# A change to a kernel

A Trainium2 kernel in raw Bass. Each change is traced through the code before it is run; then its result is given, and at the end why.

## The inputs

From the reference program:

~~~python
D_MODEL = 1024
BATCH = 1
SEQ = 256
DEPTH = 1
N_HEADS = 8
QK_NOPE_DIM = 64
QK_ROPE_DIM = 32
V_HEAD_DIM = 64
Q_LORA_RANK = 256
KV_LORA_RANK = 256
ROPE_THETA = 10000.0
ATTN_WIDTH = N_HEADS * V_HEAD_DIM
Q_BLOCK = 128
FOURIER_GROUPS = 8
FOURIER_GROUP_DIM = 64
FOURIER_WIDTH = FOURIER_GROUPS * FOURIER_GROUP_DIM
N_BRANCHES = 2
N_EXPERT_GROUPS = 4
EXPERTS_PER_GROUP = 8
N_EXPERTS = N_EXPERT_GROUPS * EXPERTS_PER_GROUP
TOP_K_INNER = 2
D_EXPERT = 256
N_ADA = 6
EPS = 1e-6
IN_SIZES = (Q_LORA_RANK, KV_LORA_RANK, QK_ROPE_DIM, FOURIER_WIDTH, N_BRANCHES * D_MODEL)
IN_SPLITS = tuple(int(v) for v in np.cumsum(IN_SIZES)[:-1])
IN_COLS = int(sum(IN_SIZES))
DEPTH_2 = 2
GRID_W = 64
CTX_LEN = 256
HEAD_DIM = 64
NA_HEADS = D_MODEL // 2 // HEAD_DIM
NA_WIN_ROWS = 8
NA_WIN_COLS = 16
DIFF_HEAD_DIM = 64
DIFF_V_DIM = 2 * DIFF_HEAD_DIM
DIFF_HEADS = D_MODEL // 2 // DIFF_V_DIM
NA_WIDTH = NA_HEADS * HEAD_DIM
DIFF_QK_WIDTH = DIFF_HEADS * 2 * DIFF_HEAD_DIM
N_MOD = 9
def setup_inputs(seed=0):
    out = dict(first_inputs(seed))
    for name, value in second_inputs(seed + 1).items():
        if name != "x":
            out[name + "_2"] = value
    return out
def setup_inputs(seed=0):
    import zlib
    import numpy as np
    out = dict(_drawn_inputs(seed))
    spreads = {}
    factors = {'g_norm_mix': 8.0,
     'g_q_lat': 8.0,
     'g_kv_lat': 8.0,
     'b_gates': 8.0,
     'g_norm_ffn': 2.821,
     'b_router_group': 6.133,
     'b_router_expert': 8.0,
     'na_rpb_2': 6.134}
    for name, (base, spread) in spreads.items():
        noise = np.random.default_rng([zlib.crc32(name.encode()), seed]).standard_normal(out[name].shape)
        drawn = base * np.exp(spread * noise) if base else spread * noise
        out[name] = __import__('jax').numpy.asarray(drawn.astype(out[name].dtype))
    for name, factor in factors.items():
        out[name] = (out[name] * factor).astype(out[name].dtype)
    return out
~~~

## The kernel

This version passes the check below. Parts that the changes do not touch are left out, as marked.

~~~python
import concourse.bass as bass
from concourse import mybir
from contextlib import ExitStack
import numpy as np
P = 128
D = 1024
KD = D // P
S = 256
TB = S // P
EPS = 1e-6
H1, NOPE, ROPE, VD = 8, 64, 32, 64
QKD = NOPE + ROPE
# ... lines 13 to 15 left out
NEXP = NG * NE8
FU = 256
D_FF = 2816
FF_UNITS = D_FF // FU
NA_H, DF_H, HD = 8, 4, 64
NKT = 2 * TB
GRID = 64
LAM_INIT = 0.2
NEG = -1e30
PAGE = 2048
SLOTS = 3
UNIT_PAGES = 3
MSLOTS = 2
ADA, FIN, MOD0, MOD1 = 0, 48, 64, 136
NMOD = 208
_o = 0
VCOL = {}
for _n, _w in (("g_mix", 8), ("g_ffn", 8), ("g_fin1", 8), ("norm_g", 48), ("g_fin2", 8), ("b_gates", 16),
               ("conv_w", 24), ("g_q", 2), ("g_kv", 2), ("c", 24), ("subln", 1)):
    VCOL[_n] = _o
    _o += _w
NVEC = _o
# ... lines 38 to 44 left out
    _n += _c
# ... lines 46 to 57 stand in the diff
    ctx = ExitStack()
    with ctx:
        def sb(name, shape, dt=f32):
            return ctx.enter_context(nc.sbuf_tensor(name, shape, dt))
        sems = {}
        def sem(name):
            if name not in sems:
                sems[name] = ctx.enter_context(nc.semaphore(name))
            return sems[name]
# ... lines 67 to 71 left out
        HT = sb("HT", [P, KD, S])
        CT = sb("CT", [P, KD, S])
# ... lines 74 to 81 left out
        MODT = sb("MODT", [P, NMOD, 2])
        MB = sb("MB", [P, NMOD, 2])
        V = sb("V", [P, NVEC])
        CA = sb("CA", [P, KD, 3])
# ... lines 86 to 105 left out
        LAMT = sb("LAMT", [P, 8])
# ... lines 107 to 118 left out
        POSI = reg(4096, S, parts=QKD).bitcast(i32)
        ANG = reg(4352, 2, S, parts=QKD)
# ... lines 121 to 127 left out
        CSA = reg(10496, 2, S, parts=QKD)
# ... lines 129 to 134 left out
        KA = reg(1024, 4, 2 * S)
# ... lines 136 to 147 left out
        PS = [ctx.enter_context(nc.psum_tensor(f"bank{b}", [P, 512], f32)) for b in range(8)]
        ACC, GU, MODB, MISC = (0, 1, 2, 3), (4, 5), 6, 7
# ... lines 150 to 155 left out
        s_modp = sem("mod_product")
        s_tile = sem("tile_done")
        s_fa = sem("act_read_tile")
        s_fd = sem("dve_read_tile")
        s_modev = sem("mod_taken")
        s_hid = sem("hid_done")
        s_hx = sem("hid_step")
        s_mx = sem("mod_step")
        s_silu = sem("silu_done")
        s_sq = sem("norm_squares")
# ... lines 166 to 168 left out
        tiles, order = {}, []
        freed = {"act": 0, "dve": 0}
        done = [0]
        def tile(name, n, banks, reader, page=None, own=None, free=None):
            for i in range(n):
                if own is not None:
                    ready = own
                elif page is None:
                    done[0] += 1
                    ready = (s_tile, done[0])
                else:
                    ready = (s_page, (page(i) if callable(page) else page + i) + 1)
                if free is not None:
                    rel = free(i)
                else:
                    freed[reader] += 1
                    rel = ({"act": s_fa, "dve": s_fd}[reader], freed[reader])
                b = banks[i % len(banks)]
                tiles[name, i] = (b, ready, rel)
                order.append((name, i))
        PA = PAGE_AT
# ... lines 190 to 216 left out
        tile("wout", 4, (0, 1), "dve", PA["wout"])
# ... lines 218 to 236 stand in the diff
                tile(f"sa{a}", 1, ((0, 1)[a % 2],), None, free=lambda i, a=a: (sem("exp2"), a + 1))
# ... lines 238 to 273 left out
        prev_free, last = {}, {}
        for key in order:
            b, _, rel = tiles[key]
# ... lines 277 to 280 left out
        def opened(pe, name, i=0):
            if prev_free[name, i] is not None:
                pe.wait_ge(*prev_free[name, i])
            return bank(name, i)
        def filled(eng, name, i=0):
            eng.wait_ge(*tiles[name, i][1])
            return bank(name, i)
        OPERANDS = {"y": (YH, YL), "yc": (YCH, YCL)}
# ... lines 289 to 296 stand in the diff
            (HT, "y", "norm_g", 16, MOD0 + 56, MOD0 + 48, 0),
# ... lines 298 to 303 left out
        SPLITS = [sum(1 for x in NORMS[:n] if x[1] in OPERANDS) for n in range(len(NORMS) + 1)]
# ... lines 305 to 326 stand in the diff
        def _(sp):
            def page(p, i=0):
                if p >= SLOTS:
                    sp.wait_ge(s_lo, i * 2 * UNIT_PAGES + (p + 1 - SLOTS))
                sp.dma_start(raw[:, p % SLOTS, :], pages[i * 2 * UNIT_PAGES + p]).then_inc(slot[p % SLOTS], 16)
            def mod_page(m, i=0):
# ... lines 333 to 343 stand in the diff
            for p in range(PA["win_g"], PA["moe"]):
                page(p)
                if m < MOD_AT["moe"]:
                    mod_page(m)
# ... lines 348 to 363 stand in the diff
                            page(PA[name] + UNIT_PAGES * u + q, i)
                        if vectors:
                            mod_page(MOD_AT[name] + u, i)
                    units(sp, PASSES[name][6], unit)
        @block.gpsimd
        def _(pool):
            def rest(p, i=0):
                pool.wait_ge(s_hi, i * SLOTS + (p + 1))
                nc.gpsimd.tensor_tensor(WL[:, p % SLOTS, :], raw[:, p % SLOTS, :], WH[:, p % SLOTS, :].bitcast(f32),
                                        ALU.subtract).then_inc(s_lo, 1)
# ... lines 374 to 379 left out
        def _(pe):
# ... lines 381 to 389 left out
            def arrived(p, i=0):
                pe.wait_ge(s_lo, i * 2 * UNIT_PAGES + (p + 1))
# ... lines 392 to 403 stand in the diff
            def norm(n):
                ps = opened(pe, f"ss{n}")
                for k in range(KD):
                    if k % 2 == 0:
                        pe.wait_ge(s_sq, NCH * n + k // 2 + 1)
                    last = mm(ps[:, 0:S], ONES[:], XR[:, k, :], start=(k == 0), stop=(k == KD - 1))
                last.then_inc(s_tile, 1)
            def y_ready(n, k=KD - 1):
                pe.wait_ge(s_y, NCH * SPLITS[n] + k // 2 + 1)
            def linear(p, ps, x, ready=None, k_tiles=KD, wcol=FU, off=0, inc=True):
                w = shaped([a[:, 0:k_tiles * wcol] for a in arrived(p)], "p (k n) -> p k n", k=k_tiles)
                for b in range(2):
                    c = off + b * P
                    for k in range(k_tiles):
                        if ready is not None and b == 0 and k % 2 == 0:
                            ready(k)
                        last = mm3(ps[:, b * S:(b + 1) * S], [a[:, k, c:c + P] for a in w], [a[:, k, :] for a in x],
# ... lines 421 to 434 stand in the diff
                def unit(u, i, vectors):
# ... lines 436 to 439 left out
                    for j in range(2):
                        w = shaped(arrived(p + j, i), "p (k g n) -> p k g n", k=KD, g=2)
                        pe.wait_ge(s_hid, i * 4 + (2 * U + j + 1))
                        for g in range(2):
                            for k in range(KD):
                                last = mm3(PS[GU[j]][:, g * S:(g + 1) * S], [a[:, k, g, :] for a in w],
# ... lines 446 to 452 stand in the diff
                        for b in range(KD):
# ... lines 454 to 460 stand in the diff
                for b in range(8):
# ... lines 462 to 466 left out
            pe.wait_ge(sem("ones"), 1)
# ... lines 468 to 472 left out
            pe.wait_ge(sem("in_small"), 16 * N_SMALL)
# ... lines 474 to 589 left out
            for q in range(4):
                ps = opened(pe, "wout", q)
                linear(PA["wout"] + q, ps, YC,
                       ready=(lambda k: pe.wait_ge(sem("merged"), k // 2 + 1)) if q == 0 else None)
# ... lines 594 to 600 left out
            last.then_inc(s_tile, 1)
            ps = opened(pe, "ct")
            pe.wait_ge(sem("comb"), 1)
            for t in range(TB):
                last = nc.tensor.transpose(ps[0:NEXP, t * P:(t + 1) * P], RW[:, 7, t * NEXP:(t + 1) * NEXP], IDENT[:])
# ... lines 606 to 635 stand in the diff
                        ps = opened(pe, f"{nm}{q}", c)
                        for t in range(TB):
                            for k in range(KD):
# ... lines 639 to 649 stand in the diff
                for kt in range(NKT):
                    last = nc.tensor.transpose(ps[:, kt * P:(kt + 1) * P], src[:, kt * P:(kt + 1) * P], IDENT[:])
                last.then_inc(s_tile, 1)
            for a in range(NA_N + 1):
                if a < NA_N:
# ... lines 655 to 661 stand in the diff
                       start=True, stop=True).then_inc(s_tile, 1)
                if a >= 1:
# ... lines 664 to 666 left out
                    if qb == 1:
# ... lines 668 to 675 left out
                        if h % 2 == 1:
# ... lines 677 to 684 stand in the diff
                ps = opened(pe, "rotb", t)
                for q in range(2):
# ... lines 687 to 693 stand in the diff
                    if a == 0:
                        pe.wait_ge(sem("rope2"), 1)
                    for mp in range(2):
                        o = HD * mp
                        ps = opened(pe, f"sd{2 * a + mp}")
                        mm(ps[:, :], QA[o:o + HD, h, qb * P:(qb + 1) * P], KA[o:o + HD, h, :],
                           start=True, stop=True).then_inc(s_tile, 1)
# ... lines 701 to 711 left out
            for t in range(2):
                ps = opened(pe, "sssub", t)
                pe.wait_ge(sem("sub_sq"), t + 1)
                mm(ps[:, :], ONES[:], XR[:, 2 * t:2 * t + 2, :].rearrange("p a t -> p (a t)"),
                   start=True, stop=True).then_inc(s_tile, 1)
# ... lines 717 to 725 left out
            norm(8)
# ... lines 727 to 739 stand in the diff
                       ready=(lambda k: pe.wait_ge(sem("bv_done"), k // 2 + 1)) if q == 0 else None)
# ... lines 741 to 746 left out
        def _(act):
            f = nc.scalar.activation
            chain = [0]
            def link(ins):
                chain[0] += 1
                ins.then_inc(s_ac, 1)
                act.wait_ge(s_ac, chain[0])
            def free(ins, name, i=0):
# ... lines 755 to 761 stand in the diff
                for c in range(NCH):
# ... lines 763 to 768 stand in the diff
                for c in range(NCH):
# ... lines 770 to 777 left out
            def split(p, i=0):
                if p >= SLOTS:
                    act.wait_ge(s_page, i * 2 * UNIT_PAGES + (p + 1 - SLOTS))
                act.wait_ge(slot[p % SLOTS], i * (2 * UNIT_PAGES // SLOTS * 16) + 16 * (p // SLOTS + 1))
                f(WH[:, p % SLOTS, :], raw[:, p % SLOTS, :], ACT.Copy).then_inc(s_hi, 1)
            at = [0]
            def after(p):
# ... lines 785 to 791 stand in the diff
                    p = p0 + UNIT_PAGES * u
                    for j in range(2):
                        act.wait_ge(s_page, i * 2 * UNIT_PAGES + (p + j + 1))
                        f(SIL[:, j, :], PS[GU[j]][:, 0:S], ACT.Silu).then_inc(s_silu, 1)
                        if p + j + SLOTS < NPAGES:
# ... lines 797 to 808 stand in the diff
                                   (WRT[:], small["wrt"], "in_small"),
                                   (BRT[:], small["brt"].partition_broadcast(P), "in_small"),
                                   (MASK[:], small["mask"], "in_small"),
# ... lines 812 to 828 stand in the diff
            ps = filled(act, "kv")
# ... lines 830 to 833 left out
            act.wait_ge(s_fa, tiles["kv", 0][2][1])
            act.wait_ge(s_y, NCH)
            f(XR[:, 0:4, :], QL, ACT.Square).then_inc(sem("lat_sq"), 1)
            ps = filled(act, "sslat")
# ... lines 838 to 843 stand in the diff
                    j = 2 * q + b
# ... lines 845 to 871 left out
            def residual_chunk(name, page=None):
                def wait(c):
                    act.wait_ge(s_fd, tiles[name, c][2][1])
                    if page is not None and c == 0:
                        after(page)
                return wait
# ... lines 878 to 884 left out
            act.wait_ge(sem("rt_d2"), 1)
# ... lines 886 to 918 stand in the diff
# ... lines 919 to 921 left out
                if a >= 1:
                    b = a - 1
                    ps = filled(act, f"pta{b}")
# ... lines 925 to 931 stand in the diff
# ... lines 932 to 941 left out
            for t in range(2):
                act.wait_ge(s_fd, tiles[f"od{2 * t + 1}", 0][2][1])
# ... lines 944 to 971 left out
        def _(dve):
            v = nc.vector
            chain = [0]
            def link(ins):
                chain[0] += 1
                ins.then_inc(s_dc, 1)
                dve.wait_ge(s_dc, chain[0])
            def free(ins, name, i=0):
                assert tiles[name, i][2][0] == s_fd
                ins.then_inc(s_fd, 1)
            def vec(name, k, n=1):
                return V[:, VCOL[name] + k:VCOL[name] + k + n]
            def two(ps):
                return ps[:, :].rearrange("p (a t) -> p a t", a=2)
            def mod_sum(m, vectors, i=0):
                w = mraw[:, m % 2, :].rearrange("p (k n) -> p k n", k=KD)
                dve.wait_ge(mslot[m % 2], i * 16 + 16 * (m // 2 + 1))
                for k in range(KD):
                    if k:
                        dve.wait_ge(s_mx, i * 2 * (KD - 1) + ((KD - 1) * m + k))
                    for slot_v, vi in enumerate(vectors):
                        out, c = MACC[:, m % 2, slot_v, :], CA[:, k, vi:vi + 1]
                        if k == 0:
                            last = v.tensor_scalar(out, w[:, k, :], c, None, ALU.mult)
                        else:
# ... lines 997 to 1011 stand in the diff
                    dve.wait_ge(s_yf, NCH * n)
                if sc is None:
                    v.tensor_copy(NA_[:], vec(gname, goff, KD)).then_inc(sem("norm_gain"), 1)
# ... lines 1015 to 1019 left out
                dve.wait_ge(*tiles[f"ss{n}", 0][2])
# ... lines 1021 to 1033 left out
            def residual(name, coef):
                dst, col = coef
# ... lines 1036 to 1042 left out
            def modcol(c, vi=0):
                return lambda k: MODT[:, c + k, vi:vi + 1]
# ... lines 1045 to 1051 stand in the diff
                def mask(e):
# ... lines 1053 to 1056 left out
                def unit(u, i, vectors):
                    U = u0 + u
                    for j in range(2):
                        done = [hx0 + steps * (2 * u + j)]
                        def step(ins):
                            done[0] += 1
                            ins.then_inc(s_hx, 1)
                            dve.wait_ge(s_hx, i * 4 * steps + done[0])
                        dve.wait_ge(s_silu, i * 4 + (2 * U + j + 1))
                        hid = SIL[:, j, :]
                        step(v.tensor_tensor(hid, PS[GU[j]][:, S:2 * S], hid, ALU.mult))
                        if routed:
                            step(v.tensor_tensor(hid, PS[MISC][:, 0:S], hid, ALU.mult))
                        step(v.tensor_copy(HH[:, j, :], hid))
                        v.tensor_tensor(HL[:, j, :], hid, HH[:, j, :].bitcast(f32), ALU.subtract).then_inc(s_hid, 1)
                        if routed and j == 1:
# ... lines 1073 to 1079 stand in the diff
            v.memset(ZW[:], 0.0)
            v.memset(SIL[:, 0, :], 0.0).then_inc(s_hid, 1)
# ... lines 1082 to 1093 stand in the diff
            MAGIC = 1.5 * 2.0 ** 23
# ... lines 1095 to 1099 left out
            parts = []
# ... lines 1101 to 1106 left out
            for part in parts:
                link(v.scalar_tensor_tensor(out=ANG, in0=AK, scalar=-part, in1=ANG, op0=ALU.mult, op1=ALU.add))
# ... lines 1109 to 1128 stand in the diff
            for half in range(2):
# ... lines 1130 to 1135 left out
                split(QL[:, k, :], OPERANDS["yc"], k).then_inc(sem("lat_n"), 1)
# ... lines 1137 to 1146 left out
            mod_step(m + 1, (0,))
# ... lines 1148 to 1154 stand in the diff
                ps = bank("rot", t)[0:QKD, 0:w * S].rearrange("p (a t) -> p a t", a=w)
# ... lines 1156 to 1158 left out
                dve.wait_ge(*tiles["rot", t][2])
            mod_step(MOD_AT["moe"] - 1, (0,))
            v.tensor_copy(KH[NOPE:QKD, :, :], QK[NOPE:QKD, 8:9, :].broadcast_to([ROPE, H1, S])).then_inc(sem("rope1"), 1)
            def max1(h):
                ps = filled(dve, f"s{h}")
                c = 4 * (h % 2)
                v.tensor_reduce(ST[:, c:c + 2], two(ps), AX.X, ALU.max, negate=True).then_inc(sem("mx1"), 1)
# ... lines 1166 to 1203 left out
                split(G[:, k, :], OPERANDS["yc"], k).then_inc(sem("merged"), 1)
# ... lines 1205 to 1271 left out
                    link(last)
# ... lines 1273 to 1297 stand in the diff
            link(last)
# ... lines 1299 to 1324 left out
            for t in range(4):
# ... lines 1326 to 1330 left out
                free(v.tensor_tensor(x, x, tmp, ALU.add), "rotb", t)
# ... lines 1332 to 1338 stand in the diff
                    c = 4 * (a % 2) + mp
# ... lines 1340 to 1349 left out
            for a in range(DF_N + 2):
# ... lines 1351 to 1353 left out
                    normd(a - 1)
# ... lines 1355 to 1360 stand in the diff
                link(v.reciprocal(RT[:], RT[:]))
# ... lines 1362 to 1367 left out
            residual("acc_01", (HT, half_gate(MOD0 + 64, 0)))
# ... lines 1369 to 1375 stand in the diff
            for q in range(4):
# ... lines 1377 to 1382 stand in the diff
                    w = vec("conv_w", 8 * tap + k)
# ... lines 1384 to 1389 left out
            for q in range(4):
                ps = filled(dve, "cb", q)
                k = slice(2 * q, 2 * q + 2)
# ... lines 1393 to 1398 stand in the diff
            residual("acc_11", (HT, half_gate(MOD1 + 64, 0)))
# ... lines 1400 to 1408 left out
    return np.concatenate([gu, dn], axis=1)
def _cols(x):
    return np.ascontiguousarray(x, dtype=np.float32).reshape(-1, P).T
def kernel(**inputs):
# ... lines 1413 to 1416 left out
    def put(name, x, at=0, width=PAGE):
        p = PAGE_AT[name] + at
        pg[p:p + len(x), :, 0:width] = x
# ... lines 1420 to 1428 left out
        put(name, w, width=w.shape[2])
# ... lines 1430 to 1435 left out
    moe = np.concatenate([_ff_pages(a["w_expert_gate"][0, e], a["w_expert_up"][0, e], a["w_expert_down"][0, e])
# ... lines 1437 to 1442 left out
    ff("ff01", ffw[0][1])
    ff("ff10", ffw[1][0])
    ff("ff11", ffw[1][1])
    proj = _page_k(a["attn_w_in_2"][0])
    put("proj_a", proj[0:6])
    put("proj_b", proj[6:12])
    put("aout", _page_k(a["attn_w_out_2"][0]))
    bg, cg, hh = (_page_k(a["conv_w_in_2"][0][:, i * D:(i + 1) * D]) for i in range(3))
    put("cin", np.concatenate([np.stack([cg, hh], 1).reshape(8, P, PAGE), bg]))
# ... lines 1452 to 1454 left out
    acts = np.stack([tokens(a["x"]), tokens(a["ctx_2"])])
    vecs = np.concatenate([_cols(a[k]) for k in ("g_norm_mix", "g_norm_ffn", "g_norm_final", "norm_g_2", "final_g_2",
# ... lines 1457 to 1474 left out
    ang = np.concatenate([(t // GRID).astype(f32)[:, None] * inv2, (t % GRID).astype(f32)[:, None] * inv2], axis=1)
    ang = np.tile(np.repeat(ang, 2, axis=1), (1, 2)).T.astype(np.float64)
# ... lines 1477 to 1483 left out
    norm = 1.0 / np.sqrt(S * 64.0)
# ... lines 1485 to 1515 left out
~~~

## The check

Each version is built for the chip and then run in the instruction-level simulator with its race detector on. The run must end, and the outputs must be finite and agree with the reference within bounds. A version can fail by a data race, a semaphore race, a deadlock, NaN or inf, wrong values, a read of memory that it has not written, or a refusal by the build. The simulator fills memory that was never written with NaN and refuses most reads of bytes that still belong to an earlier tile.

## Change 1, to the kernel above

~~~diff
--- before.py
+++ after.py
@@ -46,12 +46,14 @@
 NPAGES = _n
 MOD_AT, _n = {}, 0
 for _name, _c in (("first", 8), ("gates", 13), ("moe", NEXP), ("ctx_ff", FF_UNITS), ("ff00", FF_UNITS),
-                  ("mixer", 7), ("ff01", FF_UNITS), ("ff10", FF_UNITS)):
+                  ("mixer", 1), ("ff01", FF_UNITS), ("ff10", FF_UNITS), ("cin", 6)):
     MOD_AT[_name] = _n
     _n += _c
 NMODP = _n
 assert 2 * NMODP == NMOD
 MOE_ADA = (FIN + 16) // 2 - MOD_AT["moe"]
+MOE_CTX = MOE_ADA + 10
+assert 2 * (MOD_AT["moe"] + MOE_CTX - 1) >= MOD0 + 16
 def build(nc, pages, mpages, acts, vecs, mbias, small):
     f32, f32r, bf16, i32 = mybir.dt.float32, mybir.dt.float32r, mybir.dt.bfloat16, mybir.dt.int32
     ALU, ACT, AX = mybir.AluOpType, mybir.ActivationFunctionType, mybir.AxisListType
@@ -218,19 +220,20 @@
         tile("ss1", 1, (MISC,), "act")
         tile("rt", 1, (0,), "dve")
         tile("ct", 1, (1,), "dve")
+        tile("ss2", 1, (MISC,), "act")
         tile("acc_moe", 4, ACC, "dve", page=lambda i: PA["moe"] + NEXP * UNIT_PAGES - 1)
-        tile("ss2", 1, (MISC,), "act")
-        tile("ss3", 1, (4,), "act")
+        tile("ss3", 1, (MISC,), "act")
         tile("ss4", 1, (MISC,), "act")
         tile("acc_ctx", 4, ACC, "dve", page=lambda i: PA["ctx_ff"] + FF_UNITS * UNIT_PAGES - 1)
+        tile("ss5", 1, (MISC,), "act")
         tile("acc_00", 4, ACC, "dve", page=lambda i: PA["ff00"] + FF_UNITS * UNIT_PAGES - 1)
-        tile("ss5", 1, (4,), "act")
+        tile("kac0", 1, (4,), "act")
         tile("ss6", 1, (MISC,), "act")
-        tile("qa", 2, (0, 1), "act", PA["proj_a"])
+        tile("kac1", 1, (5,), "act")
+        tile("kax", 2, (0, 1), "act", page=PA["proj_a"])
         for i in range(2):
-            tile(f"ka{i}", 2, ((2, 3), (4, 5))[i], "act", page=lambda j, i=i: PA["proj_a"] + 2 + i)
-        for i in range(2):
-            tile(f"va{i}", 2, ((0, 1), (2, 3))[i], "dve", page=lambda j, i=i: PA["proj_a"] + 4 + i)
+            tile(f"va{i}", 2, ((2, 3), (4, 5))[i], "dve", page=lambda j, i=i: PA["proj_a"] + 2 + i)
+        tile("qa", 2, (0, 1), "act", PA["proj_a"] + 4)
         NA_N = NA_H * TB
         for a in range(NA_N + 1):
             if a < NA_N:
@@ -289,8 +292,8 @@
         NORMS = [
             (HT, "y", "g_mix", 0, ADA + 8, ADA, 0),
             (HT, "y", "g_ffn", 0, ADA + 32, ADA + 24, 0),
+            (CT, "yc", "norm_g", 0, MOD0 + 8, MOD0, 1),
             (HT, "h", "g_fin1", 0, FIN + 8, FIN, 0),
-            (CT, "yc", "norm_g", 0, MOD0 + 8, MOD0, 1),
             (HT, "y", "norm_g", 0, MOD0 + 8, MOD0, 0),
             (CT, "yc", "norm_g", 8, MOD0 + 32, MOD0 + 24, 1),
             (HT, "y", "norm_g", 8, MOD0 + 32, MOD0 + 24, 0),
@@ -305,22 +308,28 @@
         N_SMALL, N_MID = 12, 4
         PASSES, _u = {}, 0
         for name, n, src, routed, acc, parts in (
-                ("moe", NEXP, "y", True, "acc_moe", ((MOE_ADA, (0,)), (NEXP - MOE_ADA, (1, 2)))),
-                ("ctx_ff", FF_UNITS, "yc", False, "acc_ctx", ((FF_UNITS, (1,)),)),
-                ("ff00", FF_UNITS, "y", False, "acc_00", ((FF_UNITS, (1,)),)),
+                ("moe", NEXP, "y", True, "acc_moe", ((MOE_ADA, (0,)), (MOE_CTX - MOE_ADA, (1, 2)), (NEXP - MOE_CTX, (1, 2)))),
+                ("ctx_ff", FF_UNITS, "yc", False, "acc_ctx", ((2, (1,)), (FF_UNITS - 2, (1,)))),
+                ("ff00", FF_UNITS, "y", False, "acc_00", ((2, (1,)), (FF_UNITS - 2, (1,)))),
                 ("ff01", FF_UNITS, "y", False, "acc_01", ((FF_UNITS, (1,)),)),
                 ("ff10", FF_UNITS, "y", False, "acc_10", ((FF_UNITS, (1,)),)),
                 ("ff11", FF_UNITS, "y", False, "acc_11", ((FF_UNITS, ()),))):
             PASSES[name] = (PA[name], _u, n, src, routed, acc, parts)
             _u += n
-        def units(eng, parts, unit):
+        def units(eng, parts, unit, between=()):
             u = 0
-            for n, vectors in parts:
-                with eng.Fori(0, n // 2) as i:
-                    unit(u, i, vectors)
-                    unit(u + 1, i, vectors)
+            for j, (n, vectors) in enumerate(parts):
+                if n == 2:
+                    unit(u, 0, vectors)
+                    unit(u + 1, 0, vectors)
+                else:
+                    with eng.Fori(0, n // 2) as i:
+                        unit(u, i, vectors)
+                        unit(u + 1, i, vectors)
                 if n % 2:
                     unit(u + n - 1, 0, vectors)
+                if j < len(between):
+                    between[j]()
                 u += n
         block = ctx.enter_context(nc.Block())
         @block.sync
@@ -333,11 +342,11 @@
                 if m >= MSLOTS:
                     sp.wait_ge(s_macc, i * 2 + (m + 1 - MSLOTS))
                 sp.dma_start(mraw[:, m % MSLOTS, :], mpages[i * 2 + m]).then_inc(mslot[m % MSLOTS], 16)
-            mod_page(0)
-            for p in range(SLOTS):
-                page(p)
-            for m in range(1, MOD_AT["gates"]):
+            for m in range(MOD_AT["gates"]):
                 mod_page(m)
+                if m == MOD_AT["gates"] - SLOTS:
+                    for p in range(SLOTS):
+                        page(p)
             for p in range(SLOTS, PA["win_g"]):
                 page(p)
             m = MOD_AT["gates"]
@@ -348,16 +357,15 @@
                     m += 1
             for name in ("moe", "ctx_ff", "ff00", "mixer", "ff01", "ff10", "cin", "ff11"):
                 if name == "mixer":
-                    for q in range(6):
-                        page(PA["proj_a"] + q)
-                        mod_page(MOD_AT["mixer"] + q)
-                    for m in range(MOD_AT["mixer"] + 6, MOD_AT["ff01"]):
-                        mod_page(m)
-                    for p in range(PA["proj_b"], PA["ff01"]):
+                    for p in range(PA["proj_a"], PA["ff01"]):
                         page(p)
+                    mod_page(MOD_AT["mixer"])
                 elif name == "cin":
                     for p in range(PA["cin"], PA["ff11"]):
                         page(p)
+                        m = p - PA["cin"]
+                        if m % 2 == 0 and m // 2 < NMODP - MOD_AT["cin"]:
+                            mod_page(MOD_AT["cin"] + m // 2)
                 else:
                     def unit(u, i, vectors, name=name):
                         for q in range(UNIT_PAGES):
@@ -392,12 +400,12 @@
                 return WH[:, p % SLOTS, :], WL[:, p % SLOTS, :]
             def shaped(pair, pattern, **sizes):
                 return [x.rearrange(pattern, **sizes) for x in pair]
-            def mod_product(m, i=0):
+            def mod_product(m, i=0, nv=1):
                 pe.wait_ge(s_macc, i * 2 + (m + 1))
                 if m:
                     pe.wait_ge(s_modev, i * 2 + m)
                 for b in range(2):
-                    for vi in range(2):
+                    for vi in range(nv):
                         last = mm(PS[MODB][:, 2 * b + vi:2 * b + vi + 1], MACC[:, m % 2, vi, b * P:(b + 1) * P],
                                   ONES[:, 0:1], start=True, stop=True, skip_group_check=True)
                 last.then_inc(s_modp, 1)
@@ -421,14 +429,15 @@
                                    k == 0, k == k_tiles - 1)
                 if inc:
                     last.then_inc(s_page, 1)
+                return last
             Y, YC = (YH, YL), (YCH, YCL)
-            def ff_pass(name):
+            def ff_pass(name, between=()):
                 p0, u0, n, src, routed, acc, parts = PASSES[name]
                 x = OPERANDS[src]
                 for b in range(4):
                     ps = opened(pe, acc, b)
                     mm(ps[:, :], ZW[:], ZW[:, 0:1].broadcast_to([P, 512]), start=True, stop=True, skip_group_check=True)
-                for b in (*GU, MISC):
+                for b in (*GU, MISC) if routed else GU:
                     rel = last_read[b]
                     if rel is not None:
                         pe.wait_ge(*rel)
@@ -446,7 +455,7 @@
                                            [a[:, k, :] for a in x], k == 0, k == KD - 1)
                         last.then_inc(s_page, 1)
                     if vectors:
-                        mod_product(MOD_AT[name] + u - 1, i)
+                        mod_product(MOD_AT[name] + u - 1, i, len(vectors))
                     w = shaped(arrived(p + 2, i), "p (j n) -> p j n", j=2)
                     for j in range(2):
                         pe.wait_ge(s_hid, i * 4 + (2 * U + j + 3))
@@ -454,7 +463,7 @@
                             last = mm3(PS[ACC[b // 2]][:, (b % 2) * S:(b % 2 + 1) * S],
                                        [a[:, j, b * P:(b + 1) * P] for a in w], (HH[:, j, :], HL[:, j, :]), False, True)
                     last.then_inc(s_page, 1)
-                units(pe, parts, unit)
+                units(pe, parts, unit, between)
             last_read = {}
             def before(name):
                 last_read.clear()
@@ -606,30 +615,29 @@
             last.then_inc(s_tile, 1)
             y_ready(1)
             before("acc_moe")
-            ff_pass("moe")
-            norm(2)
+            def context_norm():
+                norm(2)
+                pe.wait_ge(*tiles["ss2", 0][2])
+            ff_pass("moe", (lambda: None, context_norm))
             norm(3)
-            norm(4)
-            y_ready(3)
+            y_ready(2)
             before("acc_ctx")
-            ff_pass("ctx_ff")
+            ff_pass("ctx_ff", (lambda: norm(4),))
             y_ready(4)
             before("acc_00")
-            ff_pass("ff00")
-            norm(5)
+            ff_pass("ff00", (lambda: norm(5),))
+            mod_product(MOD_AT["mixer"] - 1)
+            y_ready(5)
+            linear(PA["proj_a"], opened(pe, "kac0"), YC, inc=False).then_inc(s_tile, 1)
             norm(6)
-            m = MOD_AT["mixer"] - 1
+            linear(PA["proj_a"] + 1, opened(pe, "kac1"), YC, inc=False).then_inc(s_tile, 1)
             for q in range(2):
-                linear(PA["proj_a"] + q, opened(pe, "qa", q), Y, ready=lambda k: y_ready(6, k))
-                mod_product(m)
-                m += 1
-            def keys(nm, base, m):
+                linear(PA["proj_a"] + q, opened(pe, "kax", q), Y, ready=(lambda k: y_ready(6, k)) if q == 0 else None)
+            def keys(nm, base):
                 for q in range(2):
                     for c, x in ((0, Y), (1, YC)):
                         linear(base + q, opened(pe, f"{nm}{q}", c), x, inc=(c == 1))
-                    if m is not None:
-                        mod_product(m + q)
-            def values(nm, base, m):
+            def values(nm, base):
                 for q in range(2):
                     w = shaped(arrived(base + q), "p (k n) -> p k n", k=KD)
                     for c, x in ((0, Y), (1, YC)):
@@ -639,11 +647,9 @@
                                 last = mm3x(ps[:, t * S:(t + 1) * S], [a[:, k, t * P:(t + 1) * P] for a in x],
                                             [a[:, k, :] for a in w], k == 0, k == KD - 1)
                     last.then_inc(s_page, 1)
-                    if m is not None:
-                        mod_product(m + q)
-            keys("ka", PA["proj_a"] + 2, m)
-            values("va", PA["proj_a"] + 4, m + 2)
-            m += 4
+            values("va", PA["proj_a"] + 2)
+            for q in range(2):
+                linear(PA["proj_a"] + 4 + q, opened(pe, "qa", q), Y)
             def turn2(name, semn, a, src):
                 ps = opened(pe, name)
                 pe.wait_ge(sem(semn), a + 1)
@@ -655,7 +661,7 @@
                     h, qb = a // TB, a % TB
                     o = HD * (h % 2)
                     if a == 0:
-                        pe.wait_ge(s_fa, tiles["ka1", 1][2][1])
+                        pe.wait_ge(s_fa, tiles["qa", 1][2][1])
                         pe.wait_ge(s_fd, tiles["va1", 1][2][1])
                     ps = opened(pe, f"sa{a}")
                     mm(ps[:, :], QA[o:o + HD, h // 2, qb * P:(qb + 1) * P], KA[o:o + HD, h // 2, :],
@@ -677,8 +683,8 @@
                             last.then_inc(sem("oa_done"), 1)
             for q in range(2):
                 linear(PA["proj_b"] + q, opened(pe, "qb", q), Y)
-            keys("kb", PA["proj_b"] + 2, None)
-            values("vb", PA["proj_b"] + 4, None)
+            keys("kb", PA["proj_b"] + 2)
+            values("vb", PA["proj_b"] + 4)
             pe.wait_ge(s_fa, tiles["kb1", 1][2][1])
             pe.wait_ge(sem("in_mid"), 16 * N_MID)
             for t in range(4):
@@ -687,7 +693,6 @@
                     x = QA[:, 2 * t + q, :] if t < 2 else KA[:, 2 * (t - 2) + q, 0:S]
                     last = mm(ps[:, q * S:(q + 1) * S], ROTB[:], x, start=True, stop=True)
                 last.then_inc(s_tile, 1)
-            mod_product(m)
             for a in range(DF_N + 1):
                 if a < DF_N:
                     h, qb = a // TB, a % TB
@@ -727,13 +732,15 @@
             y_ready(8)
             before("acc_10")
             ff_pass("ff10")
-            mod_product(NMODP - 1)
             norm(9)
             for q in range(4):
                 linear(PA["cin"] + 2 * q, opened(pe, f"cg{q}"), Y, ready=lambda k: y_ready(9, k))
                 linear(PA["cin"] + 2 * q + 1, opened(pe, f"ch{q}"), Y)
+                mod_product(MOD_AT["cin"] - 1 + q)
             for q in range(4):
                 linear(PA["cin"] + 8 + q, opened(pe, "cb", q), Y)
+                if q < 3:
+                    mod_product(MOD_AT["cin"] + 3 + q)
             for q in range(4):
                 ps = opened(pe, "cout", q)
                 linear(PA["cout"] + q, ps, YC,
@@ -755,7 +762,10 @@
                 assert tiles[name, i][2][0] is s_fa or tiles[name, i][2][0] == s_fa
                 ins.then_inc(s_fa, 1)
             def norm(n, src_ready=None):
-                src, dst, _, _, sc, sh, vi = NORMS[n]
+                norm_squares(n, src_ready)
+                norm_result(n)
+            def norm_squares(n, src_ready=None):
+                src = NORMS[n][0]
                 if n:
                     act.wait_ge(s_yf, NCH * n)
                     act.wait_ge(s_y, NCH * SPLITS[n])
@@ -763,6 +773,8 @@
                     if src_ready is not None:
                         src_ready(c)
                     f(XR[:, 2 * c:2 * c + 2, :], src[:, 2 * c:2 * c + 2, :], ACT.Square).then_inc(s_sq, 1)
+            def norm_result(n):
+                src, dst, _, _, sc, sh, vi = NORMS[n]
                 ps = filled(act, f"ss{n}")
                 free(f(RT[:, 0:S], ps[:, 0:S], ACT.Sqrt, bias=EPSC[:, 0:1], scale=1.0 / D), f"ss{n}")
                 out = HT if dst == "h" else XR
@@ -785,7 +797,7 @@
                 while at[0] <= min(p + SLOTS, NPAGES - 1):
                     split(at[0])
                     at[0] += 1
-            def ff_pass(name):
+            def ff_pass(name, between=()):
                 p0, u0, n, src, routed, acc, parts = PASSES[name]
                 assert at[0] == p0 + SLOTS
                 def unit(u, i, vectors):
@@ -797,12 +809,16 @@
                             split(p + j + SLOTS, i)
                     if p + 2 + SLOTS < NPAGES:
                         split(p + 2 + SLOTS, i)
-                units(act, parts, unit)
+                units(act, parts, unit, between)
                 at[0] = p0 + UNIT_PAGES * n + SLOTS
             def soft_exp(out, ps, bias, total):
                 return f(out, ps, ACT.Exp, bias=bias, accum_out=total)
-            for dst, src, s_in in ((V[:], vecs, "in_vecs"), (HT[:], acts[0], "in_x"), (MB[:], mbias, "in_mb"),
-                                   (POSI, small["pos"].partition_broadcast(QKD), "in_small"),
+            for dst, src, s_in in ((V[:], vecs, "in_vecs"), (HT[:], acts[0], "in_x"), (MB[:], mbias, "in_mb")):
+                act.dma_start(dst, src).then_inc(sem(s_in), 16)
+            act.wait_ge(sem("in_vecs"), 16)
+            f(CA[:].rearrange("p k v -> p v k"), V[:, VCOL["c"]:VCOL["c"] + 24].rearrange("p (v k) -> p v k", v=3),
+              ACT.Silu).then_inc(sem("silu_c"), 1)
+            for dst, src, s_in in ((POSI, small["pos"].partition_broadcast(QKD), "in_small"),
                                    (INVF[:], small["invf"], "in_small"), (WKR, small["wkr"], "in_small"),
                                    (ROTA, small["rota"], "in_small"), (IDENT[:], small["ident"], "in_small"),
                                    (DFTD, small["dftd"], "in_small"), (DFTS, small["dfts"], "in_small"),
@@ -812,17 +828,11 @@
                                    (REV[:], small["rev"].partition_broadcast(P), "in_small"),
                                    (LAMV, small["lam"].partition_broadcast(P), "in_small")):
                 act.dma_start(dst, src).then_inc(sem(s_in), 16)
-            act.wait_ge(sem("in_vecs"), 16)
-            f(CA[:].rearrange("p k v -> p v k"), V[:, VCOL["c"]:VCOL["c"] + 24].rearrange("p (v k) -> p v k", v=3),
-              ACT.Silu).then_inc(sem("silu_c"), 1)
-            after(-1)
-            act.wait_ge(sem("lam_dot"), 1)
-            f(LAMT[:, 2:4], LAMT[:, 0:2], ACT.Exp).then_inc(sem("lam_exp"), 1)
-            act.wait_ge(sem("ang"), 1)
-            f(CSA, ANG, ACT.Sin).then_inc(sem("csa"), 1)
             act.wait_ge(sem("eps"), 1)
             act.wait_ge(sem("in_x"), 16)
-            norm(0)
+            norm_squares(0)
+            after(-1)
+            norm_result(0)
             ps = filled(act, "q")
             free(f(QL[:, 0:KL, :], ps[:, :].rearrange("p (a t) -> p a t", a=2), ACT.Copy), "q")
             after(PA["win_q"])
@@ -838,6 +848,10 @@
             free(f(RT[:, :], ps[:, :], ACT.Sqrt, bias=EPSC[:, 0:1], scale=1.0 / LORA), "sslat")
             after(PA["win_f"])
             after(PA["win_f"] + 1)
+            act.wait_ge(sem("lam_dot"), 1)
+            f(LAMT[:, 2:4], LAMT[:, 0:2], ACT.Exp).then_inc(sem("lam_exp"), 1)
+            act.wait_ge(sem("ang"), 1)
+            f(CSA, ANG, ACT.Sin).then_inc(sem("csa"), 1)
             for q in range(8):
                 ps = filled(act, "g", q)
                 for b in range(2):
@@ -886,33 +900,37 @@
             f(RW[:, 1, 8:10], RW[:, 1, 8:10], ACT.Exp).then_inc(sem("rt_exp"), 1)
             act.wait_ge(sem("comb"), 1)
             act.dma_start(CT[:], acts[1]).then_inc(sem("in_ctx"), 16)
-            ff_pass("moe")
-            norm(2, residual_chunk("acc_moe"))
-            act.wait_ge(sem("in_ctx"), 16)
-            norm(3)
-            norm(4)
-            ff_pass("ctx_ff")
-            ff_pass("ff00")
-            norm(5, residual_chunk("acc_ctx"))
-            norm(6, residual_chunk("acc_00"))
+            def context_squares():
+                act.wait_ge(sem("in_ctx"), 16)
+                norm_squares(2)
+            ff_pass("moe", (context_squares, lambda: norm_result(2)))
+            norm(3, residual_chunk("acc_moe"))
+            norm_squares(4)
+            ff_pass("ctx_ff", (lambda: norm_result(4),))
+            norm_squares(5, residual_chunk("acc_ctx"))
+            ff_pass("ff00", (lambda: norm_result(5),))
+            norm_squares(6, residual_chunk("acc_00"))
             for dst, src in ((BT0, small["bt"][:, 0:BTN]), (BT1, small["bt"][:, BTN:]), (CSB, small["csb"]),
                              (ROTB[:], small["rotb"])):
                 act.dma_start(dst, src).then_inc(sem("in_mid"), 16)
             def two(ps):
                 return ps[:, :].rearrange("p (a t) -> p a t", a=2)
-            def q_and_k(kind, base):
+            def queries(kind, base):
                 for q in range(2):
                     free(f(QA[:, 2 * q:2 * q + 2, :], two(filled(act, f"q{kind}", q)), ACT.Copy, scale=HD ** -0.5),
                          f"q{kind}", q)
                     after(base + q)
-                for q in range(2):
-                    for c in range(2):
-                        nm = f"k{kind}{q}"
-                        free(f(KA[:, 2 * q:2 * q + 2, c * S:(c + 1) * S], two(filled(act, nm, c)), ACT.Copy), nm, c)
-                    after(base + 2 + q)
-                for q in range(2):
-                    after(base + 4 + q)
-            q_and_k("a", PA["proj_a"])
+            def key_half(nm, i, q, c):
+                free(f(KA[:, 2 * q:2 * q + 2, c * S:(c + 1) * S], two(filled(act, nm, i)), ACT.Copy), nm, i)
+            key_half("kac0", 0, 0, 1)
+            norm_result(6)
+            key_half("kac1", 0, 1, 1)
+            for q in range(2):
+                key_half("kax", q, q, 0)
+                after(PA["proj_a"] + q)
+            for q in range(2):
+                after(PA["proj_a"] + 2 + q)
+            queries("a", PA["proj_a"] + 4)
             for a in range(NA_N + 1):
                 if a < NA_N:
                     act.wait_ge(sem("mx2"), a + 1)
@@ -925,7 +943,13 @@
                     h, qb = b // TB, b % TB
                     f(PT2[:, h % 2, :, qb * P:(qb + 1) * P], ps[:, :].rearrange("p (a t) -> p a t", a=NKT), ACT.Copy)\
                         .then_inc(sem("pt2"), 1)
-            q_and_k("b", PA["proj_b"])
+            queries("b", PA["proj_b"])
+            for q in range(2):
+                for c in range(2):
+                    key_half(f"kb{q}", c, q, c)
+                after(PA["proj_b"] + 2 + q)
+            for q in range(2):
+                after(PA["proj_b"] + 4 + q)
             for a in range(DF_N + 1):
                 if a < DF_N:
                     for mp in range(2):
@@ -997,15 +1021,15 @@
                             last = v.scalar_tensor_tensor(out=out, in0=w[:, k, :], scalar=c, in1=out,
                                                           op0=ALU.mult, op1=ALU.add)
                     last.then_inc(s_mx if k < KD - 1 else s_macc, 1)
-            def mod_take(m, i=0):
+            def mod_take(m, i=0, nv=1):
                 dve.wait_ge(s_modp, i * 2 + (m + 1))
-                cols = (lambda x: x[:, bass.ds(i * 4 + 2 * m, 2), :]) if not isinstance(i, int) else \
-                    (lambda x: x[:, 2 * m:2 * m + 2, :])
-                v.tensor_tensor(cols(MODT), PS[MODB][:, 0:4].rearrange("p (b v) -> p b v", v=2), cols(MB),
+                cols = (lambda x: x[:, bass.ds(i * 4 + 2 * m, 2), 0:nv]) if not isinstance(i, int) else \
+                    (lambda x: x[:, 2 * m:2 * m + 2, 0:nv])
+                v.tensor_tensor(cols(MODT), PS[MODB][:, 0:4].rearrange("p (b v) -> p b v", v=2)[:, :, 0:nv], cols(MB),
                                 ALU.add).then_inc(s_modev, 1)
             def mod_step(m, vectors=(1,), i=0):
                 mod_sum(m, vectors, i)
-                mod_take(m - 1, i)
+                mod_take(m - 1, i, len(vectors))
             def norm(n):
                 src, dst, gname, goff, sc, sh, vi = NORMS[n]
                 if n:
@@ -1045,7 +1069,7 @@
             def half_gate(c, vi=0):
                 link(v.tensor_scalar(HG[:], MODT[:, c:c + KD, vi], 0.5, None, ALU.mult))
                 return lambda k: HG[:, k:k + 1]
-            def ff_pass(name):
+            def ff_pass(name, between=()):
                 p0, u0, n, src, routed, acc, parts = PASSES[name]
                 steps = 3 if routed else 2
                 hx0 = hx[0]
@@ -1073,7 +1097,7 @@
                             mask(i * 2 + (u + 1))
                     if vectors:
                         mod_step(MOD_AT[name] + u, vectors, i)
-                units(dve, parts, unit)
+                units(dve, parts, unit, between)
                 hx[0] += steps * 2 * n
             hx = [0]
             v.memset(EPSC[:], EPS).then_inc(sem("eps"), 1)
@@ -1082,12 +1106,20 @@
             v.memset(SIL[:, 1, :], 0.0).then_inc(s_hid, 1)
             v.memset(MACC[:], 0.0)
             v.memset(ONES[:], 1.0).then_inc(sem("ones"), 1)
+            dve.wait_ge(sem("ones"), 1)
+            dve.wait_ge(sem("in_mb"), 16)
+            dve.wait_ge(sem("in_vecs"), 16)
+            dve.wait_ge(sem("silu_c"), 1)
+            mod_sum(0, (0,))
+            for m in range(1, MOD_AT["gates"]):
+                mod_step(m, (0,))
+            mod_take(MOD_AT["gates"] - 1)
+            dve.wait_ge(s_modev, MOD_AT["gates"])
+            norm(0)
             dve.wait_ge(sem("in_small"), 16 * N_SMALL)
             for t in range(2):
                 link(v.tensor_tensor(LAMV[:, 2 * t, :], LAMV[:, 2 * t, :], LAMV[:, 2 * t + 1, :], ALU.mult))
             v.tensor_reduce(LAMT[:, 0:2], LAMV[:, 0:4:2, :], AX.X, ALU.add).then_inc(sem("lam_dot"), 1)
-            dve.wait_ge(sem("in_mb"), 16)
-            dve.wait_ge(sem("in_vecs"), 16)
             link(v.tensor_copy(AK[:, 0, :], POSI))
             link(v.tensor_scalar(ANG[:, 0, :], AK[:, 0, :], INVF[:, 0:1], None, ALU.mult))
             link(v.tensor_copy(ANG[:, 1, :], ANG[:, 0, :]))
@@ -1109,20 +1141,8 @@
             link(v.tensor_scalar(ANG[:, 0, :], ANG[:, 0, :], float(np.pi / 2), None, ALU.add))
             PI = float(np.nextafter(np.float32(np.pi), np.float32(0)))
             v.tensor_scalar(ANG, ANG, PI, -PI, ALU.min, ALU.max).then_inc(sem("ang"), 1)
-            link(v.tensor_scalar(LAMT[:, 5:6], vec("subln", 0), 1.0 - LAM_INIT, None, ALU.mult))
-            dve.wait_ge(sem("lam_exp"), 1)
-            link(v.tensor_tensor(LAMT[:, 4:5], LAMT[:, 2:3], LAMT[:, 3:4], ALU.subtract))
-            link(v.tensor_scalar(LAMT[:, 4:5], LAMT[:, 4:5], LAM_INIT, None, ALU.add))
-            dve.wait_ge(sem("silu_c"), 1)
-            mod_sum(0, (0,))
-            for m in range(1, MOD_AT["gates"]):
-                mod_step(m, (0,))
-            mod_take(MOD_AT["gates"] - 1)
-            dve.wait_ge(s_modev, MOD_AT["gates"])
-            norm(0)
             for q in range(2):
                 free(v.tensor_copy(FT[:, 2 * q:2 * q + 2, :], two(filled(dve, "f", q))), "f", q)
-            dve.wait_ge(sem("csa"), 1)
             v.memset(QK[0:NOPE, 8, :], 0.0).then_inc(sem("kr_zero"), 1)
             dve.wait_ge(*tiles["sslat", 0][2])
             link(v.reciprocal(RT[:], RT[:]))
@@ -1148,7 +1168,12 @@
             for t in range(TB):
                 free(v.tensor_copy(V1[:, t, :], filled(dve, f"v{t}")[:, :]), f"v{t}")
             mod_step(m + 2, (0,))
+            link(v.tensor_scalar(LAMT[:, 5:6], vec("subln", 0), 1.0 - LAM_INIT, None, ALU.mult))
+            dve.wait_ge(sem("lam_exp"), 1)
+            link(v.tensor_tensor(LAMT[:, 4:5], LAMT[:, 2:3], LAMT[:, 3:4], ALU.subtract))
+            link(v.tensor_scalar(LAMT[:, 4:5], LAMT[:, 4:5], LAM_INIT, None, ALU.add))
             filled(dve, "rot", 4)
+            dve.wait_ge(sem("csa"), 1)
             link(v.tensor_tensor(QK, QK, CSA[:, 0:1, :].broadcast_to([QKD, 9, S]), ALU.mult))
             for t in range(5):
                 w = 2 if t < 4 else 1
@@ -1273,25 +1298,19 @@
             last.then_inc(sem("comb"), 1)
             free(v.tensor_copy(COMBT, filled(dve, "ct")[0:NEXP, 0:S]), "ct")
             dve.wait_ge(*tiles["ct", 0][2])
-            ff_pass("moe")
+            ff_pass("moe", (lambda: None, lambda: norm(2)))
             residual("acc_moe", (HT, modcol(ADA + 40)))
-            norm(2)
             norm(3)
-            norm(4)
-            ff_pass("ctx_ff")
+            ff_pass("ctx_ff", (lambda: norm(4),))
             residual("acc_ctx", (CT, half_gate(MOD0 + 16, 1)))
-            ff_pass("ff00")
+            ff_pass("ff00", (lambda: norm(5),))
             residual("acc_00", (HT, half_gate(MOD0 + 16, 0)))
-            norm(5)
+            mod_take(MOD_AT["mixer"] - 1)
             norm(6)
-            m = MOD_AT["mixer"]
-            for q in range(4):
-                mod_step(m + q)
             for q in range(2):
                 for c in range(2):
                     ps = filled(dve, f"va{q}", c)
                     free(v.tensor_copy(VA[:, 2 * c:2 * c + 2, q * S:(q + 1) * S], two(ps)), f"va{q}", c)
-                mod_step(m + 4 + q)
             dve.wait_ge(sem("in_mid"), 16 * N_MID)
             for h in range(NA_H):
                 last = v.tensor_tensor(bias_of(h), bias_of(h), MASK[:].unsqueeze(1).broadcast_to([P, 6, GRID]), ALU.add)
@@ -1332,7 +1351,6 @@
                 dve.wait_ge(*tiles["rotb", t][2])
             v.memset(ST[:, 31:32], 0.0).then_inc(sem("rope2"), 1)
             split(XR[:, 0:4, :], OPERANDS["y"], slice(0, 4)).then_inc(sem("na_split"), 1)
-            mod_step(MOD_AT["ff01"] - 1)
             def maxd(a):
                 for mp in range(2):
                     ps = filled(dve, f"sd{2 * a + mp}")
@@ -1355,6 +1373,7 @@
                 if a >= 2 and (a - 2) % 2 == 1:
                     h = (a - 2) // 2
                     free(v.tensor_copy(MG[:, h, :], filled(dve, f"od{h}")[:, 0:S]), f"od{h}")
+            mod_sum(MOD_AT["mixer"], (1,))
             for t in range(2):
                 dve.wait_ge(*tiles["sssub", t][2])
                 k = slice(2 * t, 2 * t + 2)
@@ -1369,7 +1388,6 @@
             norm(8)
             ff_pass("ff10")
             residual("acc_10", (HT, half_gate(MOD1 + 16, 0)))
-            mod_take(NMODP - 1)
             norm(9)
             link(v.memset(UU[:, :, 0:1], 0.0))
             link(v.memset(UU[:, :, S + 1:S + 2], 0.0))
@@ -1377,6 +1395,7 @@
                 ps = filled(dve, f"ch{q}")
                 dve.wait_ge(*tiles[f"cg{q}", 0][2])
                 free(v.tensor_tensor(UU[:, 2 * q:2 * q + 2, 1:S + 1], two(ps), CG[:, 2 * q:2 * q + 2, :], ALU.mult), f"ch{q}")
+                mod_step(MOD_AT["cin"] + q)
             dve.wait_ge(*tiles["ch3", 0][2])
             for tap in range(3):
                 for k in range(KD):
@@ -1393,6 +1412,10 @@
                 free(v.tensor_tensor(BV[:, k, :], two(ps), VV[:, k, :], ALU.mult), "cb", q)
                 dve.wait_ge(*tiles["cb", q][2])
                 split(BV[:, k, :], OPERANDS["yc"], k).then_inc(sem("bv_done"), 1)
+                if q < 2:
+                    mod_step(MOD_AT["cin"] + 4 + q)
+                elif q == 2:
+                    mod_take(NMODP - 1)
             residual("cout", (HT, modcol(MOD1 + 40)))
             norm(10)
             ff_pass("ff11")
~~~

### Trace

1. The diff in order:
   - `MOD_AT`: mixer shrinks to 1 page, and cin gains 6 at the end. `MOE_CTX` is added.
   - Tiles: ss2 moves ahead of acc_moe, and ss3 moves to MISC. New kac0 and kac1 (banks 4, 5) and kax (0, 1, pages proj_a+0..1). va takes pages +2, +3 on banks (2,3),(4,5). qa takes pages +4, +5.
   - `NORMS`: the first context norm becomes index 2.
   - `PASSES`/`units`: moe has 11+10+11 units, ctx_ff and ff00 have 2+9, with `between` hooks.
   - Sync: first mod and weight pages reordered, and the mixer and cin mod pages moved.
   - PE: `mod_product` takes `nv`; norms run between parts; proj_a consumers are reordered; products move into cin.
   - Act: norm split in two, inputs reordered, Exp/Sin later, keys and queries reordered.
   - DVE: `mod_take` takes `nv`; first modulation and norm 0 come earlier; lam later; mod steps follow the new places.

2. Modulation numbering. Offsets are first 0, gates 8, moe 21, ctx_ff 53, ff00 64, mixer 75, ff01 76, ff10 87, cin 98, end 104; 2*104 = 208 = NMOD. `MOE_ADA` = 32-21 = 11, `MOE_CTX` = 21, and the assertion is 2*41 = 82 >= 80. After moe unit 20, page 41 is summed and page 40 taken, so columns through 81 exist. Norm 2 needs 64..79. Closed.

3. Does `nv` leave a read column unwritten? At u=11, `mod_product(31, nv=2)` reads MACC parity 1, vector slot 1. `v.memset(MACC[:], 0.0)` wrote it, and `mod_sum(33)` comes after `mod_take(31)`. Context norm 5 reads slot 1 of columns 88..103, pages 44..51, all taken with nv=2. Page 52 is taken at ctx_ff u=0 with nv=1 on both PE and DVE. The context gate needs columns 80..87, pages 40..43. Closed.

4. Is bank MISC shared unsafely by ss2 and the routed mask? At the end of unit 20 PE has waited `s_hid` for both halves. Each such increment follows `hid, PS[MISC][:, 0:S], hid`, which reads MISC. After norm 2, `pe.wait_ge(*tiles["ss2", 0][2])` holds the next unit until Act has read the sum. The mask product lines themselves are left out, inside the start of `unit`. On the printed lines it closes.

5. Tile counts. PE increments `s_tile` for ss2, ss3, ss4, ss5, kac0, ss6, kac1; the declarations without a page come in that order. Act frees in the order ss2, ss3, ss4, ss5, kac0, ss6, kac1, kax0, kax1, qa0, qa1, again the declared order. `linear(..., inc=False).then_inc(s_tile, 1)` gives kac one tile increment and no page increment; kax then gives the page increment. The weights of page 0 are used by kac0 before kax 0 releases the page. Closed.

6. Operands while norms overlap passes. Norm 2 writes YC while moe reads Y; norm 4 writes Y while ctx_ff reads YC; norm 5 writes YC while ff00 reads Y. `y_ready(2)` at its last chunk is NCH*2+4 with `SPLITS[2]` = 2, and norm 3 does not split, so `SPLITS[4]` = 3 fits norm 4. Closed.

7. Does the moved modulation in the mixer and cin deadlock? After ff00, PE does product 74 and DVE takes 74. `mod_page(75)` follows the pages up to ff01. The last of these waits `s_lo` only for two pages before it, reached before the differential attention finishes. DVE sums 75 after that attention, and ff01 unit 0 takes it; norm 8's last column 151 belongs to page 75.
   In cin, DVE sums 98 after ch0 and PE makes product 98 after ch1. Sum 101 follows ch3 and product 101 follows cb0. Sums 102 and 103 follow cb0 and cb1, and products 102 and 103 follow cb1 and cb2. DVE takes 97..103 in the same order, and the mod pages go out with cin pages 0, 2, .., 10. No cycle.

8. Startup. DVE waits "ones", "in_mb", "in_vecs", "silu_c"; Act issues those DMAs and the Silu before any wait on DVE. `norm_squares(0)` waits eps, set by the first memset. `after(-1)` waits for pages that Sync issues after mod page 5, needing DVE sums 0..3, which need nothing from Act beyond silu_c. PE's matching lines are left out. Sin now runs after the win_f pages, and DVE waits csa before using CSA. The addresses that might alias ANG are mostly left out, so nothing follows there.

9. Which weights do the reordered proj_a pages hold? Before: `tile("qa", ..., PA["proj_a"])`, keys at `PA["proj_a"] + 2`, values at `PA["proj_a"] + 4`. The host writes

   `proj = _page_k(a["attn_w_in_2"][0])`
   `put("proj_a", proj[0:6])`

   so pages 0, 1 are query weights, 2, 3 keys and 4, 5 values, as the passing kernel uses them.

10. After: `linear(PA["proj_a"], opened(pe, "kac0"), YC, inc=False)` and `linear(PA["proj_a"] + q, opened(pe, "kax", q), Y, ...)` feed KA from pages 0, 1. `values("va", PA["proj_a"] + 2)` feeds VA from 2, 3. `linear(PA["proj_a"] + 4 + q, opened(pe, "qa", q), Y)` feeds QA from 4, 5.
    Does the host change with them? The last hunk ends inside the device program, before `_cols` and `kernel`, and the host `put` line is printed and untouched. Does Sync permute pages? `for p in range(PA["proj_a"], PA["ff01"]): page(p)` sends them in index order.
    So KA holds x·Wq, VA holds x·Wk and QA holds x·Wv for the neighbourhood half. All pages have the same shape, so nothing refuses; the values are finite and wrong.

11. Does the error reach the output? These heads form half of the attention result, which goes through aout into HT with a gate, then on through ff01, ff10, the convolution and ff11. Permuted independent weight matrices give an unrelated attention result, not a rounding difference. proj_b keeps its order q +0, k +2, v +4 and is right.

12. Weighing. The waits, counts and bank handovers that are printed close. The certain fault, on every schedule, is that the proj_a consumers were reordered while the host packing stayed query, key, value. It raises no race and no NaN. The forecast is a completed run whose values disagree with the reference. A remaining chance lies in unseen aliasing, which would show as another fault first.

Verdict before the run: it gives wrong values (chance of passing: 4 in 100).

### Result

The version deadlocked.

~~~text
DeadlockException: Deadlock detected!
simulate(): machine quiescent with 8 timeline(s) still parked — deadlock:
  Core 0: ACT waits for PE, PE waits for ACT.
  The program has branches, so an instruction said to be still to come may never run.
  Core 0: ACT is stuck at I-9698 (Activation, kernel.py:807): page_used (Sem107) is 23 and must be >= 24. PE I-2434 (Matmult, kernel.py:393) would add 1, but comes 53 instructions after I-2367, where PE is stuck; 112 more instructions would add to it.
  Core 0: PE is stuck at I-2367 (RegisterMove, just before kernel.py:448): act_read_tile (Sem111) is 18 and must be >= 19. ACT I-9821 (Activation, kernel.py:779) would add 1, but comes 63 instructions after I-9698, where ACT is stuck; 27 more instructions would add to it.
  Core 0: PL is stuck at I-949 (TensorTensor, kernel.py:380): page_hi (Sem105) is 26 and must be >= 27. ACT I-9705 (Activation, kernel.py:794) would add 1, but comes 2 instructions after I-9698, where ACT is stuck; 109 more instructions would add to it.
  Core 0: DVE is stuck at I-11511 (TensorTensor, kernel.py:1091): silu_done (Sem117) is 0 and must be >= 1. ACT I-9698 (Activation, kernel.py:807) would add 1, but ACT is stuck at it; 53 more instructions would add to it.
  Core 0: SP is stuck at I-13964 (FusedRegOps, just before kernel.py:340): page_lo (Sem106) is 26 and must be >= 27. PL I-941 (TensorTensor, kernel.py:380) adds 1 on each pass of its loop, and PL is stuck in 
~~~

## Trying a fix

PE waits for act_read_tile 19 (it is 18) just before line 448, where `ff_pass` waits for `last_read`. ACT would add it at line 779, the ss2 `Sqrt`, but ACT is stuck at the first pass's Silu, needing page_used 24, which PE adds inside the pass. The message is cut in SP's line. The moved line `tile("ss2", 1, (MISC,), "act")` now precedes acc_moe, so `before("acc_moe")`, whose body is left out, likely gathers ss2's release for MISC. That release comes only between parts of this pass. The declaration must follow acc_moe; dropping the MISC wait would lose ss1's release. Steps 9 to 12 found a separate fault: `put("proj_a", proj[0:6])` must supply key, value, query pages. Packing them so keeps the new device order.

~~~diff
--- before.py
+++ after.py
@@ -221,6 +221,6 @@
         tile("rt", 1, (0,), "dve")
         tile("ct", 1, (1,), "dve")
+        tile("acc_moe", 4, ACC, "dve", page=lambda i: PA["moe"] + NEXP * UNIT_PAGES - 1)
         tile("ss2", 1, (MISC,), "act")
-        tile("acc_moe", 4, ACC, "dve", page=lambda i: PA["moe"] + NEXP * UNIT_PAGES - 1)
         tile("ss3", 1, (MISC,), "act")
         tile("ss4", 1, (MISC,), "act")
@@ -1468,5 +1468,5 @@
     ff("ff11", ffw[1][1])
     proj = _page_k(a["attn_w_in_2"][0])
-    put("proj_a", proj[0:6])
+    put("proj_a", np.concatenate([proj[2:6], proj[0:2]]))
     put("proj_b", proj[6:12])
     put("aout", _page_k(a["attn_w_out_2"][0]))
~~~

The swap leaves every count alone: acc_moe takes no `s_tile` number and frees on DVE's counter, while ss2 keeps its Act number and its predecessor ss1 in MISC. PE then enters the pass after ss1's release. The host order gives keys, values and queries to the matching consumers. A second fault may lie behind the deadlock, such as an overlap in left-out region addresses or in the mask handover around norm 2; the printed counts close, so a pass is more likely. Chance of passing: 77 in 100.

The patched version passed the check.

The run confirms that the two hunks together complete with values within bounds; it did not test either alone, and the patched version was not run on a chip. The swap cures the cycle and gives up nothing of the change. The body of `before` was guessed. Line 448 is among the left-out first lines of `unit`, and is not itself the wait: the printed `pe.wait_ge(*rel)` stands ahead of the loop, and the `RegisterMove` at which PE is stuck fits the loop's set-up directly behind that wait. Striking MISC from the routed loop, called a loss of ss1's release, is another place: `y_ready(1)` likely orders that read already, through DVE's wait on `tiles[f"ss{n}", 0][2]`.

## Why change 1 failed

The deciding rule is the code's: a semaphore wait must not depend on work queued behind it. The entry wait is derived from the order of the tile declarations; the lines that derive it are left out, so this is inferred from the release that the message names and from the run with the two declarations swapped back. Before the change acc_moe stood ahead of ss2, so the wait on MISC named a release made before the pass. A chip would hang too, since these are real semaphore waits in the program. The second rule is the host's: the order of the packed pages must match the projections that consume them.

The trace in hindsight. Step 4 failed. It tested MISC only at the hook, `pe.wait_ge(*tiles["ss2", 0][2])`, and never ran the opening loop of `ff_pass`, with `rel = last_read[b]` and `pe.wait_ge(*rel)`. Step 1 listed "ss2 moves ahead of acc_moe"; step 5 used the new order only for tile counts, and no step followed it to the entry of the moe pass, so step 12's claim that the printed waits close was false. The printed call `before("acc_moe")`, with MISC still in the routed loop, would have raised the question whose release that wait names.

Steps 9 to 11 found a real second fault by reading, which the deadlock hid. The patched version repacks the pages as `proj[2:6], proj[0:2]`; the wrong values alone were not run.

Step 7 said a page waits for one "two pages before it"; with `SLOTS = 3`, `p + 1 - SLOTS` means three before.

To carry over. When a change moves a tile's declaration in a list from which waits are derived, recompute the wait at each `before(...)` and pass entry, and check that the release it names does not come from work inside that pass or behind it.
